# SiluS: gate-product inputs from ytd fetched ahead into a dedicated rotating buffer in the t3p pool

A Trainium2 kernel in Tile, reviewed for correctness before it was run.

## The reference

~~~python
import math
import jax
import jax.numpy as jnp
from jax import lax
import numpy as np
D_MODEL = 1024
BATCH = 1
SEQ = 2048
DEPTH = 1
HEAD_DIM = 64
A_Q_HEADS = 8
A_KV_HEADS = 2
A_WINDOW = 128
B_GROUPS = ((128, 1), (512, 4), (2048, 16))
B_HEADS_PER_GROUP = 8
A_WIDTH = A_Q_HEADS * HEAD_DIM
B_WIDTH = B_HEADS_PER_GROUP * HEAD_DIM
N_BRANCHES = 2
N_BUCKETS = 32
MAX_DISTANCE = 1024
REL_HEADS = A_Q_HEADS + len(B_GROUPS) * B_HEADS_PER_GROUP
PROJ_SIZES = (A_WIDTH, A_KV_HEADS * HEAD_DIM, A_KV_HEADS * HEAD_DIM,
              len(B_GROUPS) * B_WIDTH, len(B_GROUPS) * B_WIDTH, len(B_GROUPS) * B_WIDTH,
              A_WIDTH, B_WIDTH, N_BRANCHES * D_MODEL)
IN_WIDTH = sum(PROJ_SIZES)
EPS = 1e-6
NEG_INF = -1e30
kernel_name = "hybrid_gated_window_dilated_attention_block"
def rms_norm(x, gain):
    xf = x.astype(jnp.float32)
    y = xf * lax.rsqrt(jnp.mean(xf * xf, axis=-1, keepdims=True) + EPS)
    return (y * gain.astype(jnp.float32)).astype(x.dtype)
def t5_bucket(rel):
    half = N_BUCKETS // 2
    max_exact = half // 2
    ret = (rel > 0).astype(jnp.int32) * half
    n = jnp.abs(rel)
    nf = jnp.maximum(n, max_exact).astype(jnp.float32)
    large = max_exact + (jnp.log(nf / max_exact) / math.log(MAX_DISTANCE / max_exact)
                         * (half - max_exact)).astype(jnp.int32)
    large = jnp.minimum(large, half - 1)
    return ret + jnp.where(n < max_exact, n, large)
def banded_attention(q, k, v, half_window, stride, bias_table, sink):
    bsz, L, H, dh = q.shape
    KV = k.shape[2]
    G = H // KV
    blk = half_window
    nb = -(-L // blk)
    Lp = nb * blk
    pad = Lp - L
    qb = jnp.pad(q, ((0, 0), (0, pad), (0, 0), (0, 0))).reshape(bsz, nb, blk, KV, G, dh)
    def windows(t):
        tp = jnp.pad(t, ((0, 0), (blk, blk + pad), (0, 0), (0, 0))).reshape(bsz, nb + 2, blk, KV, dh)
        return jnp.concatenate([tp[:, :-2], tp[:, 1:-1], tp[:, 2:]], axis=2)
    kw = windows(k)
    vw = windows(v)
    scores = jnp.einsum('bnqkgd,bnmkd->bkgnqm', qb, kw).astype(jnp.float32)
    qi = jnp.arange(blk)
    mi = jnp.arange(3 * blk)
    rel = mi[None, :] - blk - qi[:, None]
    bias = bias_table[t5_bucket(rel * stride)]
    bias = bias.transpose(2, 0, 1).reshape(KV, G, 1, blk, 3 * blk).astype(jnp.float32)
    blocks = jnp.arange(nb)[:, None, None] * blk
    qpos = blocks + qi[None, :, None]
    kpos = blocks - blk + mi[None, None, :]
    valid = (kpos >= 0) & (kpos < L) & (jnp.abs(kpos - qpos) <= half_window)
    logits = jnp.where(valid, scores + bias, NEG_INF)
    lse = jax.nn.logsumexp(logits, axis=-1)
    if sink is not None:
        lse = jnp.logaddexp(lse, sink.astype(jnp.float32).reshape(KV, G, 1, 1))
    probs = jnp.exp(logits - lse[..., None])
    out = jnp.einsum('bkgnqm,bnmkd->bnqkgd', probs.astype(v.dtype), vw)
    out = out.reshape(bsz, Lp, H, dh)[:, :L]
    lse = lse.transpose(0, 3, 4, 1, 2).reshape(bsz, Lp, H)[:, :L]
    return out, lse
def dilated_group(q, k, v, window, dilation, bias_table):
    bsz, S, H, dh = q.shape
    L = S // dilation
    def to_sub(t):
        return t.reshape(bsz, L, dilation, H, dh).transpose(0, 2, 1, 3, 4).reshape(bsz * dilation, L, H, dh)
    out, lse = banded_attention(to_sub(q), to_sub(k), to_sub(v), window // (2 * dilation),
                                dilation, bias_table, None)
    out = out.reshape(bsz, dilation, L, H, dh).transpose(0, 2, 1, 3, 4).reshape(bsz, S, H, dh)
    lse = lse.reshape(bsz, dilation, L, H).transpose(0, 2, 1, 3).reshape(bsz, S, H)
    return out, lse
def head_rms_norm(t, gain):
    return rms_norm(t, gain)
def setup_inputs(seed: int = 0) -> dict:
    key = jax.random.key(seed)
    ks = jax.random.split(key, 16)
    f32 = jnp.float32
    x = jax.random.normal(ks[0], (BATCH, SEQ, D_MODEL), f32)
    norm_gain = 1.0 + 0.02 * jax.random.normal(ks[1], (DEPTH, D_MODEL), f32)
    w_in = jax.random.normal(ks[2], (DEPTH, D_MODEL, IN_WIDTH), f32) * D_MODEL ** -0.5
    q_norm_a = 1.0 + 0.02 * jax.random.normal(ks[3], (DEPTH, HEAD_DIM), f32)
    k_norm_a = 1.0 + 0.02 * jax.random.normal(ks[4], (DEPTH, HEAD_DIM), f32)
    q_norm_b = 1.0 + 0.02 * jax.random.normal(ks[5], (DEPTH, HEAD_DIM), f32)
    k_norm_b = 1.0 + 0.02 * jax.random.normal(ks[6], (DEPTH, HEAD_DIM), f32)
    sink_a = 0.5 * jax.random.normal(ks[7], (DEPTH, A_Q_HEADS), f32)
    rel_bias = 0.5 * jax.random.normal(ks[8], (N_BUCKETS, REL_HEADS), f32)
    w_branch_a = jax.random.normal(ks[9], (DEPTH, A_WIDTH, D_MODEL), f32) * A_WIDTH ** -0.5
    w_branch_b = jax.random.normal(ks[10], (DEPTH, B_WIDTH, D_MODEL), f32) * B_WIDTH ** -0.5
    b_merge = 0.1 * jax.random.normal(ks[11], (DEPTH, N_BRANCHES, D_MODEL), f32)
    w_out = jax.random.normal(ks[12], (DEPTH, D_MODEL, D_MODEL), f32) * D_MODEL ** -0.5
    return {"x": x, "norm_gain": norm_gain, "w_in": w_in, "q_norm_a": q_norm_a,
            "k_norm_a": k_norm_a, "q_norm_b": q_norm_b, "k_norm_b": k_norm_b,
            "sink_a": sink_a, "rel_bias": rel_bias, "w_branch_a": w_branch_a,
            "w_branch_b": w_branch_b, "b_merge": b_merge, "w_out": w_out}
def reference(x, norm_gain, w_in, q_norm_a, k_norm_a, q_norm_b, k_norm_b, sink_a,
              rel_bias, w_branch_a, w_branch_b, b_merge, w_out):
    bsz, S, D = x.shape
    n_groups = len(B_GROUPS)
    scale = HEAD_DIM ** -0.5
    split_idx = [int(i) for i in np.cumsum(PROJ_SIZES)[:-1]]
    for layer in range(DEPTH):
        h = rms_norm(x, norm_gain[layer])
        proj = h @ w_in[layer]
        qa, ka, va, qb, kb, vb, ga, gb, mg = jnp.split(proj, split_idx, axis=-1)
        qa = head_rms_norm(qa.reshape(bsz, S, A_Q_HEADS, HEAD_DIM), q_norm_a[layer]) * scale
        ka = head_rms_norm(ka.reshape(bsz, S, A_KV_HEADS, HEAD_DIM), k_norm_a[layer])
        va = va.reshape(bsz, S, A_KV_HEADS, HEAD_DIM)
        ya, _ = banded_attention(qa, ka, va, A_WINDOW, 1, rel_bias[:, :A_Q_HEADS], sink_a[layer])
        ya = ya.reshape(bsz, S, A_WIDTH) * jax.nn.silu(ga)
        qb = head_rms_norm(qb.reshape(bsz, S, n_groups, B_HEADS_PER_GROUP, HEAD_DIM), q_norm_b[layer]) * scale
        kb = head_rms_norm(kb.reshape(bsz, S, n_groups, B_HEADS_PER_GROUP, HEAD_DIM), k_norm_b[layer])
        vb = vb.reshape(bsz, S, n_groups, B_HEADS_PER_GROUP, HEAD_DIM)
        outs = []
        lses = []
        for g, (window, dilation) in enumerate(B_GROUPS):
            c0 = A_Q_HEADS + g * B_HEADS_PER_GROUP
            o, l = dilated_group(qb[:, :, g], kb[:, :, g], vb[:, :, g], window, dilation,
                                 rel_bias[:, c0:c0 + B_HEADS_PER_GROUP])
            outs.append(o)
            lses.append(l)
        alpha = jax.nn.softmax(jnp.stack(lses, axis=0), axis=0)
        yb = jnp.sum(alpha[..., None].astype(x.dtype) * jnp.stack(outs, axis=0), axis=0)
        yb = yb.reshape(bsz, S, B_WIDTH) * jax.nn.silu(gb)
        br_a = ya @ w_branch_a[layer]
        br_b = yb @ w_branch_b[layer]
        gates = jax.nn.sigmoid(mg.reshape(bsz, S, N_BRANCHES, D).astype(jnp.float32)
                               + b_merge[layer].astype(jnp.float32)).astype(x.dtype)
        merged = gates[:, :, 0] * br_a + gates[:, :, 1] * br_b
        x = x + merged @ w_out[layer]
    return x
_drawn_inputs = setup_inputs
def setup_inputs(seed=0):
    import zlib
    import numpy as np
    out = dict(_drawn_inputs(seed))
    spreads = {}
    factors = {'norm_gain': 8.0,
     'q_norm_a': 8.0,
     'k_norm_a': 8.0,
     'q_norm_b': 8.0,
     'k_norm_b': 8.0,
     'sink_a': 8.0,
     'rel_bias': 3.027,
     'b_merge': 8.0}
    for name, (base, spread) in spreads.items():
        noise = np.random.default_rng([zlib.crc32(name.encode()), seed]).standard_normal(out[name].shape)
        drawn = base * np.exp(spread * noise) if base else spread * noise
        out[name] = jnp.asarray(drawn.astype(out[name].dtype))
    for name, factor in factors.items():
        out[name] = (out[name] * factor).astype(out[name].dtype)
    return out
~~~

## The kernel before

This version passed the check below.

Parts that the change does not touch are left out, as marked.

~~~python
from contextlib import ExitStack
import heapq
import numpy as np
import concourse.bass as bass
import concourse.tile as tile
from concourse import mybir
from concourse.masks import make_identity
F32 = mybir.dt.float32
F16 = mybir.dt.float16
I32 = mybir.dt.int32
AF = mybir.ActivationFunctionType
OP = mybir.AluOpType
AX = mybir.AxisListType
PSUM = bass.MemoryType.PSUM
DRAM = bass.MemoryType.DRAM
S = 2048
D = 1024
NT = S // 128
NCH = D // 128
HD = 64
EPS = 1e-6
DIL = (1, 4, 16)
QKE = 2.0 ** -22
PSC = 2.0 ** 14
VSC = 2.0 ** -16
SX = 2.0 ** 8
SE = S + 256
NG = 12
# ... lines 29 to 37 left out
UNITS = unit_order()
NU = len(UNITS)
NPAIR = 8 * NU
EVAC = (0.015, 0.025, 0.11)
NORM = (0.028, 0.14, 0.324, 0.63, 0.748, 0.908, 0.972, 1.155, 1.24)
LS = 2.899
LAGS = {'A': (-0.03, 0, 0.017, 0.142, 0.274, 0.354, 0.434), 'B': (-0.156, -0.001, 0.06, 0.2, 0.32, 0.456, 0.556)}
LV = {'A': 1.065, 'B': 1.829}
OUT = 0.007
A_MERGE = (0.085, 0.224, 0.51, 0.59, 1.398, 0.699)
B_MERGE = (-0.037, 0.133, 0.333, 0.507, 0.665, 0.991)
Y_PART = (-0.02, 0.571, 0.797, 0.981, 1.031)
GATE = (-0.062, 0.084, 0.255)
W_STEP = (0.1, 0.6, 1.9, 0.445, 4.186, 0.117, 0.301)
W_MAX = (3.542, 3.596)
G_PREP = (5.907,)
N_PREP = (5.948, 6.756, 7.277)
Y_MAX = (0.02, 0.445, 0.485)
S_AT = (0.2, 44.0)
P_AT, P_LATE, R8, PS, Y_AT, WS, WF = (17.0, 27.0), (1.0, 11.0, 21.0, 31.0), 3.0, .9, 11.3, 2.0, .3
Y_S = 4.0
M_AT = {0: (1.0, (5.0, 6.6, 8.2, 9.8, 11.4, 13.0, 14.6)), 1: (1.0, (6.5, 8.7, 10.9, 13.1, 15.3, 17.5, 19.7)),
        7: (.7, (3.5, 5.4, 7.3, 9.2, 11.1, 13.5, 26.4))}
X_SQ = (5.098, 1.401, 9.651, 2.051)
X_CH = (9.3, 2.65, 1.024, 0.955, 1.155, 1.305)
X_ST = (1.3, 0.179)
X_G = (7.5, 15.282, 45.87)
X_GP = (2.1, 5.694, 7.094, 7.694, 8.894, 10.194)
X_GS = 6.5
X_W = (14.0, 38.0, 48.0, 1.1, 4.8, 5.2, 6.3, 0.6, 50.255)
X_TH = (0.8, 2.173, 3.5)
XT_BUFS = 14
KQ_BUFS = 6
VT_BUFS = 10
PT_BUFS = 4
N_BIAS_A = 384
N_BIAS_B = 256
def block_kernel(tc, x, w_units, w_gate, w_mrg, w_out, w_bra, w_brk, gain, qkg, sink, bias_a, bias_b, b_merge, out):
    nc = tc.nc
    V = nc.vector
    A = nc.scalar
    G = nc.gpsimd
    T = nc.tensor
    es = ExitStack()
    cst = es.enter_context(tc.tile_pool(name="cst", bufs=1))
    xs = ExitStack()
    xp = xs.enter_context(tc.tile_pool(name="xp", bufs=1, side="right"))
    wps = ExitStack()
    wp = wps.enter_context(tc.tile_pool(name="wp", bufs=2, side="right"))
    sm = es.enter_context(tc.tile_pool(name="sm", bufs=4))
    us = es.enter_context(tc.tile_pool(name="us", bufs=1))
    ubuf = us.tile([128, 192], F32, name="ubuf")
# ... lines 90 to 93 left out
    dr = es.enter_context(tc.tile_pool(name="dr", bufs=1, space=DRAM))
    done = set()
    idf = cst.tile([128, 128], F32, name="idf")
    make_identity(nc, idf[:])
    ones = cst.tile([128, 128], F32, name="ones")
    G.memset(ones[:], 1.0)
    XH = xp.tile([128, NCH, SE], F16, name="XH")
    XL = xp.tile([128, NCH, SE], F16, name="XL")
    gp2, gi2 = [], []
    def pow2(mx, name):
        m = sm.tile([128, 1], F32, name="pw_m")
        V.tensor_scalar(m[:], mx, 2.0 ** -14, None, OP.max)
        p = sm.tile([128, 1], F32, name="pw_p")
        V.tensor_scalar(p[:].bitcast(I32), m[:].bitcast(I32), 0x7F800000, None, OP.bitwise_and)
        r = sm.tile([128, 1], F32, name="pw_r")
# ... lines 109 to 115 left out
    def raw_tile():
        return wp.tile([128, NCH, 384], F32, name="wraw", bufs=1)
    wfull = {}
    def split_tiles(u):
        wfull[u] = [wp.tile([128, 3584], F16, name=f"w{k}") for k in "hl"]
        return [t[:, :3072].rearrange("p (a b) -> p a b", b=384) for t in wfull[u]]
    def w_load(u, parts=(0, 1, 2, 3)):
# ... lines 123 to 126 left out
        for i in parts:
            nc.sync.dma_start(out=raw[:, 2 * i:2 * i + 2, :n], in_=src[:, 2 * i:2 * i + 2, :])
    held = [False, True]
    def norm_sum(sq, n=4):
# ... lines 131 to 136 left out
    def norm_pow(ps):
        held[0] = False
        m = sm.tile([128, 1], F32, name="wm1")
        V.tensor_reduce(m[:], ps, AX.X, OP.add)
        V.tensor_scalar(m[:], m[:], 2.0 ** -28, None, OP.max)
        p = sm.tile([128, 1], F32, name="pw_p")
# ... lines 143 to 149 left out
    def w_square(u, i):
        raw = wtiles[u][0]
        if i == 0:
            wtiles[u] += split_tiles(u) + [sm.tile([128, 4], F32, name="wsq")]
# ... lines 154 to 187 left out
    def rs_guess(a, n):
        y = sm.tile([128, 10], F32, name="rs_y")
# ... lines 190 to 192 left out
    def rs_newton(a, yv, r, n, pool):
        t = sm.tile([128, 10], F32, name="rs_t")
# ... lines 195 to 204 left out
    zd = [dr.tile([2, S, 132], F32, name=f"zd{p}") for p in range(4)]
    ytd = dr.tile([8, 128, S], F32, name="ytd")
    gtd = [dr.tile([128, S], F32, name=f"gtd{c}") for c in range(2)]
    mgd = dr.tile([2, 8, 128, S], F32, name="mgd")
    ymx = us.tile([128, 32], F32, name="ymx")
# ... lines 210 to 212 left out
    gp = gps.enter_context(tc.tile_pool(name="gp", bufs=1, side="right"))
    pj_p = main.enter_context(tc.tile_pool(name="pj", bufs=2, space=PSUM))
    s_p = main.enter_context(tc.tile_pool(name="sp", bufs=3, space=PSUM))
    pt_p = main.enter_context(tc.tile_pool(name="pt", bufs=1, space=PSUM))
    norm_bank = [lambda: pt_p.tile([128, 512], F32, name="pt")]
    pv_p = main.enter_context(tc.tile_pool(name="pv", bufs=2, space=PSUM))
    order = ExitStack()
    order.enter_context(tc.manual_schedule())
    def tproj(ps, wh, wl, c0, q, nch=NCH, XHt=XH, XLt=XL, ch0=0):
        for f in tproj_list(ps, wh, wl, c0, q, nch, XHt, XLt, ch0):
            f()
    def tproj_list(ps, wh, wl, c0, q, nch=NCH, XHt=XH, XLt=XL, ch0=0):
        n = 3 * nch
        ts = slice(512 * q, 512 * q + 512)
        out = []
        for ch in range(ch0, ch0 + nch):
            for w, xx in ((wh, XHt), (wh, XLt), (wl, XHt)):
                i = len(out)
                out.append(lambda w=w, xx=xx, ch=ch, i=i: T.matmul(
                    ps[:], lhsT=w[:, ch, c0:c0 + 128], rhs=xx[:, ch, ts], start=(i == 0), stop=(i == n - 1)))
        return out
    gw = {}
    def g_load(c, raw=None):
        if raw is None:
            raw = sp0.tile([128, NCH, 128], F32, name="graw", bufs=2)[:]
        nc.sync.dma_start(out=raw, in_=w_gate[c])
        gw[c] = [raw]
    def g_square(c):
        gh = sp0.tile([128, NCH, 128], F16, name="gh", bufs=2)
        gl = sp0.tile([128, NCH, 128], F16, name="gl", bufs=2)
        sq = sm.tile([128, 1], F32, name="gsq")
# ... lines 244 to 263 left out
    def g_step(c, q):
        assert ("g", c) in done
        gh, gl, ih = gw[c][:3]
        ps = pj_p.tile([128, 512], F32, name="pj")
        return tproj_list(ps, gh, gl, 0, q), gate_steps(ps, c, q, ih, None)
    def gate_steps(ps, c, q, ih, m):
        th = []
        def tanh():
            th.append(gp.tile([128, 512], F32, name="yo", bufs=3))
            if m is None:
                A.activation(th[0][:], ps[:], AF.Tanh, scale=ih[:])
            else:
                i = 8 * (m % 2) + m // 2
                A.activation(th[0][:], ps[:], AF.Tanh, bias=bmh[:, i:i + 1], scale=ih[:])
        def gate():
            if m is None:
                V.scalar_tensor_tensor(th[0][:], th[0][:], 1.0, ps[:], OP.add, OP.mult)
            else:
                V.tensor_scalar(th[0][:], th[0][:], 1.0, None, OP.add)
        def store():
            d = gtd[c][:] if m is None else mgd[m % 2, m // 2]
            nc.sync.dma_start(out=d[:, 512 * q:512 * q + 512], in_=th[0][:])
            done.add(("gt", c, q))
        return tanh, gate, store
# ... lines 288 to 307 left out
    sp0 = st.enter_context(tc.tile_pool(name="sp0", bufs=1))
    qg = sp0.tile([128, 4, HD], F32, name="qg")
    snk = cst.tile([128, 8], F32, name="snk")
    nsnk = cst.tile([128, 8], F32, name="nsnk")
    bmt = cst.tile([128, 16], F32, name="bmt")
    GT, ISIG, NSIG = [], [], []
    bmh = cst.tile([128, 16], F32, name="bmh")
    xts, xss, xps = {}, {}, {}
    def x_load(t):
        xts[t] = sp0.tile([128, D], F32, name="xt", bufs=XT_BUFS)
        nc.sync.dma_start(out=xts[t][:], in_=x[128 * t:128 * t + 128, :])
    def small_loads():
        nc.sync.dma_start(out=qg[:], in_=qkg.broadcast_to([128, 4, HD]))
        nc.sync.dma_start(out=snk[:], in_=sink.broadcast_to([128, 8]))
        nc.sync.dma_start(out=bmt[:], in_=b_merge)
    def small_scales():
        V.tensor_scalar(nsnk[:], snk[:], -1.0, None, OP.mult)
# ... lines 325 to 327 left out
    def x_square(t):
        g = groups[t]
        if t == g[0]:
            xss[g] = [sm.tile([128, 4], F32, name="xss")]
        jk = sp0.tile([128, D], F16, name="jk")
# ... lines 333 to 337 left out
    def x_newton(g):
        ss, y = xss[g]
        xss[g] = sm.tile([128, 4], F32, name="xr")
# ... lines 341 to 344 left out
    gb = sp0.tile([128, D], F32, name="gb")
    def gain_load():
        nc.sync.dma_start(out=gb[:], in_=gain.broadcast_to([128, D]))
    def gain_scale():
        m = sm.tile([128, 1], F32, name="gm")
# ... lines 350 to 356 left out
    def x_turn(t, h):
        xps[t, h] = ps = s_p.tile([128, 4, 128], F32, name="s")
# ... lines 359 to 369 left out
    def head_gain(b):
        g = cst.tile([128, HD], F32, name=f"g{b}")
        V.scalar_tensor_tensor(g[:], qg[:, 2 * b, :], -(HD ** -0.5), qg[:, 2 * b + 1, :], OP.mult, OP.mult)
        m = sm.tile([128, 1], F32, name="gm")
# ... lines 374 to 423 left out
    at(X_W[8] + 3, small_scales)
    def stream(pos, share, mm):
        for k, m in enumerate(mm):
            until(pos + share * k / len(mm))
            m()
        return pos + share
    pos = 0
    for q in range(4):
# ... lines 432 to 435 left out
        for c in range(2):
            mm, after = g_step(c, q)
            pos = stream(pos, 5.2, mm)
            for k, f in enumerate(after):
                at(pos + X_TH[k], f)
# ... lines 441 to 443 left out
    wk = main.enter_context(tc.tile_pool(name="wk", bufs=2, reuse_waits="tile"))
    bp = main.enter_context(tc.tile_pool(name="bp", bufs=1, reuse_waits="tile"))
    def xclass(X, g, r):
        return X[:].rearrange("p c (j d) -> p c d j", d=DIL[g])[:, :, r, :]
    class Unit:
        def __init__(self, u):
# ... lines 450 to 463 left out
            if self.kind == "A" or self.g == 0:
                self.nm = us.tile([128, NT, self.nq], F32, name=f"nm{self.kind}", bufs=2)
        def scales(self):
            s, inv = wtiles[self.u][1:3]
            sig = sm.tile([128, 1], F32, name="sig")
# ... lines 469 to 475 left out
        def bias_load(self):
            big = self.u % 2 == 0
            b = bp.tile([128, 4, N_BIAS_A] if big else [128, 4, 128], F32, name=f"b{self.u % 2}")
            if self.kind == "A":
                self.bias = b
                nc.sync.dma_start(out=b[:], in_=bias_a[self.idx])
            else:
                self.bias = b[:].rearrange("p a b -> p (a b)")[:, :2 * N_BIAS_B].rearrange("p (a b) -> p a b", a=2)
                nc.sync.dma_start(out=self.bias[:], in_=bias_b[self.idx, self.g])
        def bias_scale(self):
            V.tensor_scalar(self.bias[:], self.bias[:], NSIG[self.br][:], None, OP.mult)
# ... lines 487 to 489 left out
    class Pair:
# ... lines 491 to 494 left out
        def matmuls(self, i):
            un, (r, c) = self.un, self.subsets[i]
            self.ps[i] = ps = pj_p.tile([128, 512], F32, name="pj")
# ... lines 498 to 514 left out
        def evac_qk(self, i):
            if i == 0:
                self.rw = wk.tile([128, 640], F32, name="rw")
            n = self.nh * HD
            A.activation(self.rw[:, n * i:n * i + n], self.ps[i][:, :n], AF.Copy)
        def v_hi(self, i):
# ... lines 521 to 524 left out
            if un.shift and self.subsets[i][1] == 0:
                vt = wk.tile([128, 2, 130], F16, name="vw", bufs=4)
            else:
                vt = wk.tile([128, 2, 130], F16, name="vt", bufs=VT_BUFS)
# ... lines 529 to 536 left out
        def square(self):
            n = 2 * self.nh * HD
            self.sp = wk.tile([128, 2, 6, 2, HD], F16, name="spl")
            self.sq = self.sp[:].rearrange("p a b c d -> p (a b c d)").bitcast(F32)
            A.activation(self.sq[:, :n], self.rw[:, :n], AF.Square)
        def stats(self):
            n = 2 * self.nh
            ss = sm.tile([128, 10], F32, name="qss")
# ... lines 545 to 547 left out
        def newton(self):
            n = 2 * self.nh
            self.rr = sm.tile([128, 10], F32, name="qr")
# ... lines 551 to 572 left out
        def turn(self):
            for i, s in enumerate(self.subsets):
                if self.un.shift and s[1] == 0:
                    kq = wk.tile([128, 6, 128], F16, name="kq0", bufs=3)
                else:
                    kq = wk.tile([128, 6, 128], F16, name="kq", bufs=KQ_BUFS)
                nc.sync.dma_start_transpose(out=kq[:], in_=self.sp[:, i].rearrange("p a b c -> p (a b c)"))
                self.un.kq[s] = kq
    class Item:
# ... lines 582 to 610 left out
        def room(self):
            un, W, w = self.un, self.W, self.width
            pr = wk.tile([128, 768], F32, name="pr")
# ... lines 614 to 618 left out
        def logits(self):
            un = self.un
            q = un.kq[(self.r, self.i)]
            if un.kind == "A":
                self.sv = [s_p.tile([128, 512], F32, name="s")[:, :self.W] for _ in range(2)]
            else:
                t = s_p.tile([128, 512], F32, name="s")
# ... lines 626 to 641 left out
        def maxima(self):
            un, W = self.un, self.W
            if not (un.kind == "A" or un.g == 0):
                self.z = wk.tile([128, 2, 66], F32, name="z", bufs=6)
# ... lines 646 to 654 left out
        def hi(self):
            n = 2 * len(self.segs)
            self.sp = wk.tile([128, 1536], F16, name="p2", bufs=3)[:, :256 * n]
# ... lines 658 to 661 left out
        def turn(self):
            n = 2 * len(self.segs)
            pt = wk.tile([128, 1536], F16, name="pt16", bufs=PT_BUFS)[:, :256 * n]
            pt = pt.rearrange("p (a b) -> p a b", b=128)
            nc.sync.dma_start_transpose(out=pt, in_=self.sp)
            self.ph, self.pl = pt[:, :n, :], pt[:, n:, :]
        def values(self):
            un, n = self.un, len(self.segs)
            self.po = pv_p.tile([128, 2, 72], F32, name="pv")
            for j in range(2):
                vh = 0 if un.kind == "A" else j
                for k, (p, c0, w) in enumerate(((self.ph, 0, HD + 1), (self.ph, 66, HD), (self.pl, 0, HD + 1))):
                    for s, key in enumerate(self.segs):
                        T.matmul(self.po[:, j, :w], lhsT=p[:, n * j + s, :], rhs=un.v[key][:, vh, c0:c0 + w],
                                 start=(k == 0 and s == 0), stop=(k == 2 and s == n - 1))
        def z_load(self):
            un, q = self.un, self.i // 2
            assert all(("z", un.idx, g, r, i) in done for g in (1, 2) for r in range(DIL[g]) for i in range(16 // DIL[g]))
            un.t[q] = zz = wk.tile([128, 3, 2, 2, 66], F32, name="zz")
            for gg in range(2):
                nc.sync.dma_start(
                    out=zz[:, 1 + gg],
                    in_=zd[un.idx][gg, 256 * q:256 * q + 256, :].rearrange("(b p) (h f) -> p b h f", p=128, h=2))
        def out(self, T0):
            un = self.un
            if un.kind == "A":
                q, b = divmod(self.i, 4)
                if q not in un.t:
                    un.t[q] = wk.tile([128, 4, 4, 66], F32, name="zz")
# ... lines 691 to 701 left out
        def z_store(self):
            un = self.un
            dst = zd[un.idx][un.g - 1].rearrange("(j d) f -> d j f", d=un.d)[
                self.r, 128 * self.i:128 * self.i + 128, :]
            nc.sync.dma_start(out=dst, in_=self.z[:].rearrange("p h f -> p (h f)"))
            done.add(("z", un.idx, un.g, self.r, self.i))
    class YPart:
        def __init__(self, chunk, q, y):
            self.chunk, self.q, self.y = chunk, q, y
        def load(self):
            self.o = gp.tile([128, 512], F32, name="yo", bufs=3)
            if self.chunk > 1:
                return
            assert ("gt", self.chunk, self.q) in done
            nc.sync.dma_start(out=self.o[:], in_=gtd[self.chunk][:, 512 * self.q:512 * self.q + 512])
        def plan(self, t):
            steps = [(t + d, f) for d, f in zip(Y_PART, (self.load, self.turn, self.gate, self.top, self.store))]
            if self.q == 3 and self.chunk < 2:
                steps += [(t + Y_PART[3] + d, f) for d, f in zip(Y_MAX, (self.max1, self.max2, self.max3))]
            chain(steps)
        def turn(self):
# ... lines 723 to 725 left out
            self.ps = pt_p.tile([128, 512], F32, name="pt")
# ... lines 727 to 740 left out
        def store(self):
            nc.sync.dma_start(out=ytd[self.chunk, :, 512 * self.q:512 * self.q + 512], in_=self.o[:])
        def max1(self):
            self.m = sm.tile([128, 1], F32, name="ym")
# ... lines 745 to 753 left out
    def a_merge(t, un, za, q):
# ... lines 755 to 757 left out
        n2, e1, e2 = (sm.tile(sh, F32, name=f"am_{k}", bufs=2) for k in "nef")
        sd = sm.tile(sh, F32, name="am_sd", bufs=2)
# ... lines 760 to 771 left out
        def product(c):
            y = wk.tile([128, 4, 2, HD], F32, name="ya")
# ... lines 774 to 780 left out
    def b_merge_q(t, un, zz, q):
# ... lines 782 to 786 left out
        mn, sd = (sm.tile(s1, F32, name=f"bm_{k}", bufs=2) for k in "ns")
        e, ed = (sm.tile([128, 3, 2, 2], F32, name=f"bm_{k}", bufs=2) for k in "ed")
# ... lines 789 to 807 left out
        def sums():
            if q % 2 == 0:
                un.y = wk.tile([128, 4, 128], F32, name="ya")
# ... lines 811 to 817 left out
    psq = us.tile([128, 16], F32, name="psq")
# ... lines 819 to 822 left out
    def piece_load(u, k):
        if k < 4:
            nc.sync.dma_start(out=pre[u][1], in_=w_bra[k])
        else:
            h, i = divmod(k - 4, 2)
            nc.sync.dma_start(out=pre[u][1].rearrange("p (a b) -> p a b", b=512), in_=w_out[h, :, 4 * i:4 * i + 4, :])
    def piece_square(u, k, half):
        v = pre[u][1][:, 1024 * half:1024 * half + 1024]
# ... lines 831 to 844 left out
    def mg_step(dc, q, k):
        ps = pj_p.tile([128, 512], F32, name="pj")
# ... lines 847 to 871 left out
    while t < NPAIR or heap or any(k >= t for k in fill):
# ... lines 873 to 896 left out
        for share, f, i, args in streams:
            until(pos)
            if args is None:
                mm, after = f(i), ()
            else:
                mm, after = f(*args)
            for k, m in enumerate(mm):
                until(pos + share * k / len(mm))
                m()
            pos += share
# ... lines 907 to 912 left out
    PROD = (("A11", 0), ("S1", 2), ("A12", 1), ("S2", 0), ("S4", 2), ("S3", 0), ("A22", 0))
    MM, MM1 = 2.59, 1.335
    tl = ExitStack()
    ps_p = tl.enter_context(tc.tile_pool(name="fps", bufs=8, space=PSUM, reuse_waits="tile"))
    held[1] = False
    norm_bank[0] = lambda: ps_p.tile([128, 512], F32, name="fps")
    tp = tl.enter_context(tc.tile_pool(name="tp", bufs=7, reuse_waits="tile"))
    sp4 = tl.enter_context(tc.tile_pool(name="sp4", bufs=2, reuse_waits="tile"))
    def big(k):
        return sp4.tile([128, 8192], F16, name=f"big{k}")
    SH, SL = ([big(k)[:].rearrange("p (j c n) -> p j c n", j=4, c=4) for _ in range(2)] for k in "hl")
    t3s = ExitStack()
    t3p = t3s.enter_context(tc.tile_pool(name="t3p", bufs=7, reuse_waits="tile"))
    def t2():
        return tp.tile([128, 512], F32, name="t2")
    def r2():
        return tp.tile([128, 512], F32, name="r2", bufs=3)
    def t3():
        return t3p.tile([128, 512], F32, name="t3")
    def t4():
        return t3p.tile([128, 512], F32, name="t4", bufs=3)
    def bank():
        return ps_p.tile([128, 512], F32, name="fps")
    (sb, ib), (so, io) = (scales[k] for k in "bo")
    ysg, yig, msc, bnd, i_o = (ucol() for _ in range(5))
    def y_scale():
        m = sm.tile([128, 1], F32, name="ym")
# ... lines 940 to 978 left out
    SJ = {"S1": 0, "S2": 1, "S3": 2, "S4": 3}
    def xform(f, lo, ch, q):
        X = (XH, XL)[lo]
        if f[0] == "S":
            return (SH, SL)[lo][q][:, SJ[f], ch, :]
        c, t0 = ch + 4 * (f != "A11"), 512 * q + 1024 * (f == "A22")
        return X[:, c, t0:t0 + 512]
    def w_sums(b11, b12, b21, b22, like, tile):
        t = [like(tile()), b12] + [like(tile()) for _ in range(2)]
# ... lines 988 to 998 left out
    def w_ready(dc, b, n):
        u = NU + dc
        def square(i):
            raw = wtiles[u][0]
            if i == 0:
                wtiles[u].append(sm.tile([128, 4], F32, name="wsq"))
            A.activation(t2()[:].rearrange("p (c n) -> p c n", c=2), raw[:, 2 * i:2 * i + 2, :256], AF.Square,
                         accum_out=wtiles[u][1][:, i:i + 1])
        def total():
# ... lines 1008 to 1028 left out
                                lambda t: t[:].rearrange("p (c n) -> p c n", c=4), t4)
            wtiles[u, "forms"] = wh, wl
            r.extend((s, srcs, sums, wh, wl))
        def hi(i):
            s, srcs, _, wh, _ = r
            A.activation(wh[:, i], srcs[i], AF.Copy, scale=s[:])
        def lo(i):
            s, srcs, _, wh, wl = r
            V.scalar_tensor_tensor(wl[:, i], srcs[i], s[:], wh[:, i], OP.mult, OP.subtract)
        at(b, split)
        for i in range(4):
            at(b + .01 + 1.2 * i, lambda i=i: r[2][i]())
        for k, i in enumerate((0, 1, 2, 3, 4, 5, 6)):
            at(b + .3 + WS * k, hi, i)
            at(b + 1.1 + WS * k, lo, i)
    def std_prep(dc, b):
        u = NU + dc
        def part(i, k):
            if (u, "n") not in wtiles:
                wtiles[u, "n"] = 1
                wtiles[u] += split_tiles(u)
            (w_hi, w_lo)[k](u, i)
        for i in range(4):
            at(b + 1.2 * i, part, i, 0)
            at(b + 1.0 + 1.2 * i, part, i, 1)
    def m_store(t, k, dc, t0):
        nc.sync.dma_start(out=mgd[k, dc, :, t0:t0 + 512], in_=t)
    def m_gate(dst, src, dc, k, im, t0, d):
        at(now[0] + d, lambda: A.activation(dst, src, AF.Tanh, bias=bmh[:, 8 * k + dc:8 * k + dc + 1], scale=im[:]))
        at(now[0] + d + .8, lambda: A.activation(dst, dst, AF.Identity, bias=ones[:, 0:1]))
        at(now[0] + d + 1.3, m_store, dst, k, dc, t0)
    class Std:
        def __init__(self, dc, k, q):
            self.dc, self.k, self.q, self.n, self.mm_us = dc, k, q, 1, 5.18
        def mm(self, i):
            w = wtiles[NU + self.dc]
            self.ps = bank()
            return tproj_list(self.ps, w[3], w[4], 128 * self.k, self.q)
        def after(self, i):
            t = t2()
            m_gate(t[:], self.ps[:], self.dc, self.k, std_im(self.dc), 512 * self.q, .2)
    class Seven:
        def mm(self, i):
            k = PROD[i][1]
            if i < 3:
                self.b[k] = bank()
            return self.matmuls(i, self.b[k], i < 3)
        def after(self, i):
            b, r = self.b, self.r
            if i == 0:
                self.copy(0, b[0])
            elif i == 1:
                self.copy(2, b[2])
            elif i == 2:
                self.sum(0, b[1])
            elif i == 3:
                self.copy(1, b[0])
            elif i == 4:
                self.sum(1, b[2])
            elif i == 5:
                self.sum(2, b[0])
            else:
                self.last(b[0])
        def copy(self, j, b):
            self.r[j] = r2() if j == 2 else t2()
            at(now[0] + .2, lambda: A.activation(self.r[j][:], b[:], AF.Copy, scale=self.scale()))
        def sum(self, j, b):
            r = self.r[j]
            self.add(r, b)
            self.out(j, r, 1.0)
        def scale(self):
            return 1.0
        def add(self, r, b):
            at(now[0] + .2, lambda: V.tensor_tensor(r[:], b[:], r[:], OP.add))
    class GateS(Seven):
        n, mm_us = 7, MM
        def __init__(self, dc, q):
            self.dc, self.q, self.b, self.r = dc, q, {}, {}
        def matmuls(self, i, ps, fresh):
            wh, wl = wtiles[NU + self.dc, "forms"]
            f = PROD[i][0]
            out = []
            for ch in range(4):
                for w, lo in ((wh, 0), (wh, 1), (wl, 0)):
                    k = len(out)
                    out.append(lambda w=w, lo=lo, ch=ch, k=k: T.matmul(
                        ps[:], lhsT=w[:, i, ch, :], rhs=xform(f, lo, ch, self.q),
                        start=(fresh and k == 0), stop=(k == 11), skip_group_check=True))
            return out
        def out(self, j, r, d):
            m_gate(r[:], r[:], self.dc, min(j, 1), wtiles[NU + self.dc, "im"],
                   512 * self.q + 1024 * (j == 2), d)
        def last(self, b):
            t = t2()
            m_gate(t[:], b[:], self.dc, 0, wtiles[NU + self.dc, "im"], 512 * self.q + 1024, .2)
    class SiluS(GateS):
        def __init__(self, g, q):
            super().__init__(8 + g, q)
            self.c0 = 2 + 2 * g
        def scale(self):
            return wtiles[NU + self.dc, "im"][:]
        def add(self, r, b):
            at(now[0] + .2, lambda: V.scalar_tensor_tensor(r[:], b[:], self.scale(), r[:], OP.mult, OP.add))
        def silu(self, src, n, t0, d, own):
            im = wtiles[NU + self.dc, "im"]
            c, k = self.c0 + n, 4 * (self.c0 + n) + t0 // 512
            y, th = t2(), t2()
            g = th
            nc.sync.dma_start(out=y[:], in_=ytd[c, :, t0:t0 + 512])
            if own:
                at(now[0] + d, lambda: A.activation(th[:], src[:], AF.Tanh))
                at(now[0] + d + .8, lambda: V.scalar_tensor_tensor(src[:], th[:], 1.0, src[:], OP.add, OP.mult))
                at(now[0] + d + 1.6, lambda: V.tensor_tensor(y[:], src[:], y[:], OP.mult))
                at(now[0] + d + 1.7, lambda: V.tensor_reduce(ymx[:, k:k + 1], y[:], AX.X, OP.max,
                                                             apply_absolute_value=True))
                at(now[0] + d + 3.0, lambda: nc.sync.dma_start(out=ytd[c, :, t0:t0 + 512], in_=y[:]))
                return
            at(now[0] + d, lambda: A.activation(th[:], src[:], AF.Tanh, scale=im[:]))
            at(now[0] + d + .8, lambda: V.scalar_tensor_tensor(g[:], th[:], 1.0, src[:], OP.add, OP.mult))
            at(now[0] + d + 1.6, lambda: V.scalar_tensor_tensor(y[:], g[:], im[:], y[:], OP.mult, OP.mult))
            at(now[0] + d + 2.4, lambda: V.tensor_reduce(ymx[:, k:k + 1], y[:], AX.X, OP.max,
                                                         apply_absolute_value=True))
            at(now[0] + d + 2.5, lambda: nc.sync.dma_start(out=ytd[c, :, t0:t0 + 512], in_=y[:]))
        def out(self, j, r, d):
            self.silu(r, min(j, 1), 512 * self.q + 1024 * (j == 2), d, True)
        def last(self, b):
            self.silu(b, 0, 512 * self.q + 1024, .2, False)
    pos = [0.0]
    def emit(g, i):
        until(pos[0])
        mm = g.mm(i)
        us = g.mm_us
        for k, m in enumerate(mm):
            until(pos[0] + us * k / len(mm))
            m()
        pos[0] += us
        until(pos[0])
        now[0] = pos[0]
        g.after(i)
    pending = []
    def late():
        if pending:
            emit(*pending.pop(0))
    def run(g):
        emit(g, 0)
        if g.n == 1:
            late()
            return
        emit(g, 1)
        late()
        emit(g, 2)
        emit(g, 3)
        late()
        emit(g, 4)
        pending.extend(((g, 5), (g, 6)))
    def run_g(g):
        emit(g, 0)
        late()
        if g.n == 1:
            return
        for i in range(1, 6):
            emit(g, i)
        pending.append((g, 6))
    def flush():
        while pending:
            pos[0] += .3
            late()
    for q in range(2):
        for ch in range(4):
            for d, f in s_build(q, ch):
                at(S_AT[q] + 8.8 * ch + .62 * d, f)
    SEQ = ((8, 0), (8, 1), (3, 0), (3, 1), (9, 0), (9, 1), (4, 0), (4, 1), (10, 0), (10, 1),
           (5, 0), (5, 1), (6, 0), (6, 1))
    GR = 18.13
    first = 16 * 5.18
    w_ready(2, .5, 21.0)
    std_prep(2, 23.0)
    ready = 31.0
    ready += R8
    for dc, free in ((8, -2.3), (3, 0), (9, 2), (4, 4), (10, 6), (5, 8), (6, 10)):
        b = max(first + GR * free + (WF if free > 0 else .3), ready + 22.0)
        w_ready(dc, ready, b - 2.5)
        s_prep(dc, b)
        ready = b + 1.2 + 7 * WS
    b = max(ready, first + GR * 11)
    w_ready(7, b, b + 21)
    std_prep(7, b + 23.0)
    ym = []
    at(first + GR * Y_AT, lambda: ym.append(y_scale()))
    at(first + GR * Y_AT + 4, lambda: ym.append(norm_sum(ym[0][:], 1)))
    at(first + GR * Y_AT + 5, lambda: y_scales(ym[1]))
    wbd = dr.tile([2, 2, 128, 7168], F16, name="wbd")
    wod = dr.tile([128, 7, 2, 4, 512], F16, name="wod")
    def piece(j, m, b):
        raw, r = [], []
        k, c = divmod(j, 2)
        sc = sb if j < 4 else so
        def tile():
            return t3p.tile([128, 256], F32, name="pc", bufs=7)
        def load():
            for h in range(2):
                for n in range(2):
                    t = tile()
                    cs = slice(512 * n + 256 * m, 512 * n + 256 * m + 256)
                    src = w_brk[k, h, c, :, cs] if j < 4 else w_out[n, :, 4 * h + j - 4, 256 * m:256 * m + 256]
                    nc.sync.dma_start(out=t[:], in_=src)
                    raw.append(t[:])
        def sums():
# ... lines 1237 to 1239 left out
        def store(x, a, e):
            o = 512 * c + 256 * m
            d = (wbd[k, x].rearrange("p (i o) -> p i o", i=7)[:, a:e, o:o + 256] if j < 4
                 else wod[:, a:e, x, j - 4, 256 * m:256 * m + 256])
            nc.sync.dma_start(out=d, in_=(XH, XL)[x][:, a:e, S:SE])
        def hi(i):
            A.activation(place(0, i), r[0][0][i], AF.Copy, scale=sc[:])
        def lo(i):
            V.scalar_tensor_tensor(place(1, i), r[0][0][i], sc[:], place(0, i), OP.mult, OP.subtract)
        at(b - 5.0, load)
        at(b, sums)
        for f in range(4):
# ... lines 1252 to 1260 left out
    WB = [None, None]
    def wbf(k, x):
        return WB[k][x][:, :7168].rearrange("p (f c m n) -> p f c m n", f=7, c=2, m=4)
    def wb_load(k):
        if WB[k] is None:
            WB[k] = [big(x) for x in "hl"]
        for a, b in ((0, 4), (4, 7)):
            for x in range(2):
                nc.sync.dma_start(out=WB[k][x][:, 1024 * a:1024 * b], in_=wbd[k, x, :, 1024 * a:1024 * b])
    at(first + GR * 13 + 8.5, wb_load, 0)
    for dc in (1, 2):
# ... lines 1272 to 1277 left out
    t3p = t3s.enter_context(tc.tile_pool(name="t3q", bufs=1, reuse_waits="tile"))
# ... lines 1279 to 1284 left out
    yp = tl.enter_context(tc.tile_pool(name="yp", bufs=8, reuse_waits="tile"))
    WB[1] = [big(x) for x in "hl"]
    yf, gt, mf = {}, {}, {}
    def y_build(s, k, b, b0=None):
        r = {}
        def load():
            r[0] = y = [WB[k][h][:, 7168:].bitcast(F32).rearrange("p (c t) -> p c t", c=4) for h in range(2)]
            for h in range(2):
                t0 = 128 * s + 1024 * h
                nc.sync.dma_start(out=y[h], in_=ytd[4 * k:4 * k + 4, :, t0:t0 + 128].rearrange("c p t -> p c t"))
        def sums(n):
            if n == 0:
                y = r[0]
                a11, a12, a21, a22 = y[0][:, 0:2], y[0][:, 2:4], y[1][:, 0:2], y[1][:, 2:4]
                u, v = (t2()[:].rearrange("p (s c n) -> p s c n", s=2, c=2) for _ in range(2))
                r[1] = (a11, u[:, 0], a12, u[:, 1], v[:, 1], v[:, 0], a22)
                r[2] = ((u[:, 0], a21, a22, OP.add), (u[:, 1], u[:, 0], a11, OP.subtract),
# ... lines 1302 to 1304 left out
        def hi(i):
            yf[s, k, i] = f = yp.tile([128, 2, 2, 128], F16, name=f"y{k}")
            A.activation(f[:, 0], r[1][i], AF.Copy, scale=ysg[:])
        def lo(i):
            f = yf[s, k, i]
            V.scalar_tensor_tensor(f[:, 1], r[1][i], ysg[:], f[:, 0], OP.mult, OP.subtract)
        at(b if b0 is None else b0, load)
        for n in range(4):
            at(b + Y_S + .4 * n, sums, n)
# ... lines 1314 to 1330 left out
    rp = rt.enter_context(tc.tile_pool(name="rp", bufs=1, side="right", reuse_waits="tile"))
    WO = rp.tile([128, 7, 2, 4, 512], F16, name="WO")
    def wo_load(i):
        nc.sync.dma_start(out=WO[:, i], in_=wod[:, i])
    def g_tiles(s, k):
        for h in range(2):
            for d in range(2):
                gt[s, k, h, d] = t = rp.tile([128, 4, 128], F32, name="g", bufs=16)
                t0 = 128 * s + 1024 * h
                nc.sync.dma_start(out=t[:], in_=mgd[k, 4 * d:4 * d + 4, :, t0:t0 + 128].rearrange("c p t -> p c t"))
    class Branch(Seven):
        n, mm_us = 7, MM1
# ... lines 1343 to 1372 left out
    def m_build(s, b):
# ... lines 1374 to 1383 left out
        def hi(i):
            mf[s, i] = f = rp.tile([128, 2, 4, 128], F16, name="mf", bufs=8)
# ... lines 1386 to 1395 left out
    class Out(Seven):
# ... lines 1397 to 1399 left out
        def load(self, hn):
            for h, n in hn:
                self.x[h, n] = t = rp.tile([128, 512], F32, name="xr", bufs=6)
                t0 = 128 * self.s + 1024 * h
                nc.sync.dma_start(out=t[:], in_=x[t0:t0 + 128, 512 * n:512 * n + 512])
        def matmuls(self, i, ps, fresh):
            m = mf[self.s, i]
# ... lines 1407 to 1414 left out
        def put(self, h, n, b, store=False):
            t = self.x[h, n]
            at(now[0] + .2, lambda: V.scalar_tensor_tensor(t[:], b[:], i_o[:], t[:], OP.mult, OP.add))
            if store:
                t0 = 128 * self.s + 1024 * h
                at(now[0] + 1.0, lambda: nc.sync.dma_start(
                    out=out[t0:t0 + 128, 512 * n:512 * n + 512], in_=t[:]))
        def after(self, i):
            b = self.b
# ... lines 1424 to 1438 left out
    AB(0)
    at(pos[0] + 9, outs[0].load, ((0, 0), (1, 1), (0, 1), (1, 0)))
    AB(1)
    for s in range(8):
# ... lines 1443 to 1447 left out
        if s < 7:
            at(p + (24.0 if s < 6 else 2.0), outs[s + 1].load, ((0, 0), (1, 1)))
            at(p + (31.0 if s < 6 else 15.5), outs[s + 1].load, ((0, 1),))
            at(p + (31.1 if s < 6 else 28.0), outs[s + 1].load, ((1, 0),))
        if s == 6:
            flush()
# ... lines 1454 to 1503 left out
_INS = ["x", "w_units", "w_gate", "w_mrg", "w_out", "w_bra", "w_brk", "gain", "qkg", "sink", "bias_a", "bias_b", "b_merge"]
def kernel(**inputs):
# ... lines 1506 to 1509 left out
    for name, a in zip(_INS, _layout(**{k: np.asarray(v) for k, v in inputs.items()})):
        a = np.ascontiguousarray(a)
        arrays[f"in_{name}_dram"] = a
        args.append(nc.dram_tensor(f"in_{name}_dram", a.shape, mybir.dt.from_np(a.dtype), kind="ExternalInput").ap())
    args.append(nc.dram_tensor("out_0_dram", (S, D), F32, kind="ExternalOutput").ap())
# ... lines 1515 to 1519 left out
~~~

## The change

The SiLU groups of the tail multiply the stored attention output `ytd` by a gate that comes out of the seven-product scheme. The change issues each `ytd` load during an earlier matmul product of the same group, so the DMA latency is hidden before the vector multiply needs the tile. The four tiles of a group go into their own `yr` tag with three slots in `t3p`, and `silu` picks them up from `self.y`. This also takes the load out of the `t2` rotation.

~~~diff
--- before.py
+++ after.py
@@ -1124,18 +1124,26 @@
     class SiluS(GateS):
         def __init__(self, g, q):
             super().__init__(8 + g, q)
             self.c0 = 2 + 2 * g
+            self.y = {}
+        def load(self, n, t0):
+            self.y[n, t0] = y = t3p.tile([128, 512], F32, name="yr", bufs=3)
+            nc.sync.dma_start(out=y[:], in_=ytd[self.c0 + n, :, t0:t0 + 512])
+        def mm(self, i):
+            if i in (0, 1, 3, 5):
+                n, h = ((0, 0), (1, 0), 0, (1, 1), 0, (0, 1))[i]
+                self.load(n, 512 * self.q + 1024 * h)
+            return super().mm(i)
         def scale(self):
             return wtiles[NU + self.dc, "im"][:]
         def add(self, r, b):
             at(now[0] + .2, lambda: V.scalar_tensor_tensor(r[:], b[:], self.scale(), r[:], OP.mult, OP.add))
         def silu(self, src, n, t0, d, own):
             im = wtiles[NU + self.dc, "im"]
             c, k = self.c0 + n, 4 * (self.c0 + n) + t0 // 512
-            y, th = t2(), t2()
+            y, th = self.y[n, t0], t2()
             g = th
-            nc.sync.dma_start(out=y[:], in_=ytd[c, :, t0:t0 + 512])
             if own:
                 at(now[0] + d, lambda: A.activation(th[:], src[:], AF.Tanh))
                 at(now[0] + d + .8, lambda: V.scalar_tensor_tensor(src[:], th[:], 1.0, src[:], OP.add, OP.mult))
                 at(now[0] + d + 1.6, lambda: V.tensor_tensor(y[:], src[:], y[:], OP.mult))
~~~

## The check

The check is the build for the chip, then a run in the instruction-level simulator with its race detector on. The run must end, and the outputs must be finite and agree with the reference within bounds. The ways it can end:

A. it passes
B. a data race: two accesses to the same memory (SBUF, PSUM or DRAM) that nothing orders, a PSUM bank conflict among them
C. a semaphore race: a wait that different increments can meet, or an increment or clear that is not ordered with a wait and can change what the wait sees
D. deadlock or hang: instructions wait on each other for ever, whether the build finds the cycle, the simulator stops, or the run times out
E. NaN or inf turns up in an output or on the way
F. wrong values: finite, but they differ from the reference by more than the check allows
G. a read of memory that was never written or still holds another tile's data, or an access out of bounds
H. the build refuses the kernel: no space, an operand or instruction that the hardware rules do not allow, or a check of the builder such as low-precision accumulation
I. the chip stops the program with an error

## The review, before the run

**Keys and order of use.** `Seven.after` calls `silu` with (n, half) = (0,0) after i=2, (1,0) after i=4, (1,1) after i=5 and (0,1) after i=6. `mm` loads (0,0) at i=0, (1,0) at i=1, (1,1) at i=3 and (0,1) at i=5. Every key exists before use, and `t0` is formed the same way on both sides. The `super()` calls and `__init__` order are fine.

**DRAM.** `ytd` chunks 2 to 7 are written in the main phase. Each region is loaded once and stored back once through the same `y` tile, so the tile orders load, multiply and store. `y_scale` at `GR * Y_AT` still follows the last store. Safe.

**Numerics, dtypes, PSUM.** The arithmetic and banks are unchanged, and every `yr` tile is fully written by its DMA.

**Space.** `yr` costs 3 × 2048 = 6144 bytes per partition. If `t3q` replaces `t3p` before the SEQ loop, it holds `t4` (6144), `pc` (7168) and `yr`, which is 19456 bytes. The earlier `t3` + `t4` took 20480 in the same place. It probably fits, but the closing line is not shown.

**Slots of `yr`: the least trusted place.** The tail is emitted by `at`/`until`, apparently still under `tc.manual_schedule()`, so each engine runs in emission order. All loads and stores here are on `nc.sync`. SEQ runs two SiLU groups back to back: `(8, 0), (8, 1)`, then 9 and 10.

Take `run_g` in steady state, with MM = 2.59 and the group starting at 0. Product 0 runs 0–2.59, the previous group's product 6 to 5.18, then product 1 to 7.77, 2 to 10.36, 3 to 12.95, 4 to 15.54 and 5 to 18.13. Product 6 is left pending.

- Y1 (0,0): loaded at 0. `silu` starts at 10.36 with d = 1.0, and its store is emitted at 10.36 + 4.0 = 14.36.
- Y2 (1,0): loaded at 5.18. Multiply at 15.54 + 2.6 = 18.14, store at 19.54.
- Y3 (1,1): loaded at 10.36, store at 22.13.
- Y4 (0,1): loaded at 15.54 into Y1's slot, which is free. It is used only after product 6, which ends at 23.31.
- Next group's Y1': `emit(g', 0)` calls `mm(0)` at 18.13.

At 18.13, Y2, Y3 and Y4 are all live, and three slots exist. Y1' needs the slot of Y2. Y2's multiply is emitted at 18.14 and its store `nc.sync.dma_start(out=ytd[c, :, t0:t0 + 512], in_=y[:])` at 19.54. That store stands behind the Y1' load on the same SP queue. The load waits for Y2's release, and the release waits for a store queued behind the load, which is a cycle.

The very first pair behaves the same way without a pending product. Y1' comes at 15.54, and Y2's store at 12.95 + 4.0 = 16.95.

If SEQ uses `run` instead, Y1' at 18.13 takes Y1's slot. Then Y2' at 20.72 finds Y2 (store at 22.13), Y3 and Y1' live, so the cycle appears one tile later.

The old code loaded `y` inside `silu`, so each tile lived about four microseconds of emission time and seven `t2` slots sufficed. Early loading stretches lifetimes across the group boundary, and four slots would be needed there.

The escape is that manual ordering ends before the tail, or that the scheduler may move Y2's store ahead of the blocked load. The finely timed `at` calls speak against that. A slot cycle would be reported at build.

Chances: A 0.24, B 0.02, C 0.01, D 0.62, E 0.01, F 0.02, G 0.02, H 0.05, I 0.01.

Forecast: D

## The result

The version deadlocked.

~~~text
DeadlockException: Deadlock detected!
Tile yr_25263 (needed by I-25264, InstDMACopy from kernel.py::1131) is waiting for a slot of tag 'yr' (without tag= or offset=, a tile's tag is its name) of pool 't3q' (bufs=3); all of that tag's slots are held by yr_25144, yr_25176, yr_25241.
If the tiles on a line above must be live at the same time, raise bufs= for their tag or give some of them another tag.
  line 1523, in kernel: with tile.TileContext(nc, schedule_with_timeline_sim=True) as tc:
~~~

## The repair

A later version passed the same check. Against the failing version:

~~~diff
--- before.py
+++ after.py
@@ -910,19 +910,19 @@
         t += 1
     main.close()
     gps.close()
     PROD = (("A11", 0), ("S1", 2), ("A12", 1), ("S2", 0), ("S4", 2), ("S3", 0), ("A22", 0))
     MM, MM1 = 2.59, 1.335
     tl = ExitStack()
     ps_p = tl.enter_context(tc.tile_pool(name="fps", bufs=8, space=PSUM, reuse_waits="tile"))
     held[1] = False
     norm_bank[0] = lambda: ps_p.tile([128, 512], F32, name="fps")
-    tp = tl.enter_context(tc.tile_pool(name="tp", bufs=7, reuse_waits="tile"))
+    tp = tl.enter_context(tc.tile_pool(name="tp", bufs=6, reuse_waits="tile"))
     sp4 = tl.enter_context(tc.tile_pool(name="sp4", bufs=2, reuse_waits="tile"))
     def big(k):
         return sp4.tile([128, 8192], F16, name=f"big{k}")
     SH, SL = ([big(k)[:].rearrange("p (j c n) -> p j c n", j=4, c=4) for _ in range(2)] for k in "hl")
     t3s = ExitStack()
     t3p = t3s.enter_context(tc.tile_pool(name="t3p", bufs=7, reuse_waits="tile"))
     def t2():
         return tp.tile([128, 512], F32, name="t2")
     def r2():
@@ -1121,19 +1121,19 @@
         def last(self, b):
             t = t2()
             m_gate(t[:], b[:], self.dc, 0, wtiles[NU + self.dc, "im"], 512 * self.q + 1024, .2)
     class SiluS(GateS):
         def __init__(self, g, q):
             super().__init__(8 + g, q)
             self.c0 = 2 + 2 * g
             self.y = {}
         def load(self, n, t0):
-            self.y[n, t0] = y = t3p.tile([128, 512], F32, name="yr", bufs=3)
+            self.y[n, t0] = y = t3p.tile([128, 512], F32, name="yr", bufs=4)
             nc.sync.dma_start(out=y[:], in_=ytd[self.c0 + n, :, t0:t0 + 512])
         def mm(self, i):
             if i in (0, 1, 3, 5):
                 n, h = ((0, 0), (1, 0), 0, (1, 1), 0, (0, 1))[i]
                 self.load(n, 512 * self.q + 1024 * h)
             return super().mm(i)
         def scale(self):
             return wtiles[NU + self.dc, "im"][:]
         def add(self, r, b):
~~~

## Which parts matter

Each of these was run through the same check:

- only the part of the repair at lines 919 to 919 (from `tp = tl.enter_context(tc.tile_pool(name="tp", bufs=7, reuse_waits="til`) of the failing version: deadlocked, as before
- only the part of the repair at lines 1130 to 1130 (from `self.y[n, t0] = y = t3p.tile([128, 512], F32, name="yr", bufs=3)`) of the failing version: was refused by the build ("ValueError: Not enough space for pool "t3q" with 21 kb per partition, max_allocated=0 in MemoryType.SB. There was 20.21875 kb per partition left /   Pool allocated at kernel.py:1286 /   line 1524, in kernel: block_kernel(tc, *args)")

## Why

**The fault.** The lines that cause it are the new load and the place where it is called:

`self.y[n, t0] = y = t3p.tile([128, 512], F32, name="yr", bufs=3)`

`if i in (0, 1, 3, 5):` followed by `self.load(n, 512 * self.q + 1024 * h)`

Four `yr` tiles are loaded per group, at products 0, 1, 3 and 5. Call them Y1 to Y4. Each is released only after its store in `silu`, which is emitted well after the product that follows the load. SEQ puts two SiLU groups side by side, for example `(8, 0), (8, 1)`, so the second group's loads begin while the first group's tiles are still live.

**Order of events with `run_g`.** Take a group that starts at 0 with one pending product before it, and MM = 2.59.
- The products start at 0 (product 0), 5.18, 7.77, 10.36, 12.95 and 15.54 (product 5). The next group's product 0 starts at 18.13.
- Y1's store is emitted at 10.36 + 1.0 + 3.0 = 14.36, so Y4, loaded at 15.54, can take Y1's slot.
- At 18.13 the next group's first load is emitted. Y2, Y3 and Y4 hold the three slots.
- Y2's store is emitted at 15.54 + 1.0 + 3.0 = 19.54, after that load.

**Order of events with `run`.** Product 5 is deferred. The next group's first load at 18.13 reuses Y1's slot. Its second load at 20.72 then finds Y2, Y3 and that new tile live, and Y2's store is emitted only at 22.13.

**The cycle.** In code order the waiter, the new load, comes first, and the holder's store comes after it. Both are issued on `nc.sync`. With emission order kept, the load waits for Y2's slot, Y2's slot waits for its store, and the store stands behind the load. The message matches: the needed `yr` tile belongs to an `InstDMACopy`, and all three slots of `yr` in `t3q` are held by other `yr` tiles. The name `t3q` also shows that `t3p` had been rebound to the second pool by then.

**The repair.** `bufs=4` removes the cycle. A group's four tiles then have a slot each, and under `run_g` each load of the next group meets a slot whose store was emitted earlier:

| Next group's load | Emitted at | Store of the tile it replaces |
|---|---|---|
| first | 18.13 | Y1, 14.36 |
| second | 23.31 | Y2, 19.54 |
| third | 28.49 | Y3, 22.13 |
| fourth | 33.67 | Y4, 26.01 |

This cures the ordering; it does not hide it from the check.

The change of `tp` from `bufs=7` to `bufs=6` has no part in the cycle. Run alone it deadlocked as before. It pays for space. With four `yr` slots `t3q` needs 6 KiB for `t4`, 7 KiB for `pc` and 8 KiB for `yr`, which is the 21 kb in the refusal, against 20.21875 kb left. One fewer `t2` slot frees 2 KiB. The `t2` rotation can give it up because `y` no longer comes from `t2()`. `bufs=4` alone was refused by the build, so both lines are needed.

**Not settled.** The calls of `run` and `run_g`, and the point where `order` is closed, are left out. The message names neither the schedule nor the pair of groups that stuck first. The pass with four slots speaks for `run_g`: under `run`, the next group's third load at 28.49 would find Y3, Y4 and that group's first two tiles live, and Y3's store is emitted only at 29.90. That emission order was binding is inferred from the deadlock and from `tc.manual_schedule()`. Moving the loads later and keeping three slots might also serve (not run).

## On a chip

The build stops, so nothing reaches the chip. If the same order were emitted, the load on the SP queue would wait for a store queued behind it and the kernel would hang, which is the unsatisfiable set of waits that the Trainium skill's "Debugging Trainium Hangs" names first among the causes of hangs. This rests on the code and the tool message; it was not run.

## The review in hindsight

The review was right and chose D. The deciding step was to lay the loads and stores of two neighbouring groups on one emission timeline: "At 18.13, Y2, Y3 and Y4 are all live, and three slots exist." It then placed Y2's store at 19.54, behind the load on the same queue. It worked out the `run` order as well, so the forecast did not hang on the calls that are left out.

It also said that "four slots would be needed there", which the repair confirms, and its 19456 bytes for `t3q` agrees with the 21 kb that the build printed for one slot more.

## What to carry to other kernels

When a load is moved ahead of its use, count the live tiles across the boundary to the next trip or group, not only inside one, and compare the emission place of each load with the last use of the tile whose slot it takes. If the load and the store that frees its slot are issued on the same queue and emission order is kept, as under `tc.manual_schedule()`, a load emitted before that store deadlocks rather than merely waits. Before raising `bufs`, add up the pool: here the fourth slot was refused until another tag in another pool gave one up.
